# A change to a kernel

A Trainium2 kernel in Tile. Each change is traced through the code before it is run; then its result is given, and at the end why.

## The inputs

From the reference program:

~~~python
D_MODEL = 1024
BATCH = 1
SEQ = 256
DEPTH = 2
N_A = DEPTH // 2
N_B = DEPTH - N_A
CONV_WIDTH = 31
N_HEADS = 8
HEAD_DIM = 64
V_DIM = 2 * HEAD_DIM
QK_WIDTH = 2 * N_HEADS * HEAD_DIM
V_WIDTH = N_HEADS * V_DIM
N_BUCKETS = 32
MAX_DISTANCE = 128
Q_BLOCK = 128
N_EXPERTS = 16
N_GROUPS = 4
EXPERTS_PER_GROUP = N_EXPERTS // N_GROUPS
TOP_K = 2
D_EXPERT = 512
ALPHA = (2.0 * DEPTH) ** 0.25
BETA = (8.0 * DEPTH) ** -0.25
LN_EPS = 1e-5
DEPTH_2 = 1
N_META = 16
SSD_HEAD_DIM = 64
SSD_INNER = D_MODEL
SSD_HEADS = SSD_INNER // SSD_HEAD_DIM
SSD_GROUPS = 2
SSD_STATE = 128
SSD_CONV = 4
CHUNK = 128
SB_HEAD_DIM = 64
SB_WIDTH = D_MODEL
SB_HEADS = SB_WIDTH // SB_HEAD_DIM
MIX_WIDTH = SSD_INNER + SB_WIDTH
D_FF = 256 * ((8 * D_MODEL // 3 + 255) // 256)
FFN_CONV = 3
EPS = 1e-6
XBC_WIDTH = SSD_INNER + 2 * SSD_GROUPS * SSD_STATE
OFF_Z = 0
OFF_XBC = OFF_Z + SSD_INNER
OFF_DT = OFF_XBC + XBC_WIDTH
OFF_Q = OFF_DT + SSD_HEADS
OFF_K = OFF_Q + SB_WIDTH
OFF_V = OFF_K + SB_WIDTH
def setup_inputs(seed=0):
    out = dict(first_inputs(seed))
    for name, value in second_inputs(seed + 1).items():
        if name != "x":
            out[name + "_2"] = value
    return out
def setup_inputs(seed=0):
    import zlib
    import numpy as np
    out = dict(_drawn_inputs(seed))
    spreads = {}
    factors = {'b_subln_g': 2.852, 'ssd_conv_b_2': 6.832, 'ffn_conv_b_2': 8.0}
    for name, (base, spread) in spreads.items():
        noise = np.random.default_rng([zlib.crc32(name.encode()), seed]).standard_normal(out[name].shape)
        drawn = base * np.exp(spread * noise) if base else spread * noise
        out[name] = __import__('jax').numpy.asarray(drawn.astype(out[name].dtype))
    for name, factor in factors.items():
        out[name] = (out[name] * factor).astype(out[name].dtype)
    return out
~~~

## The kernel

This version passes the check below. Parts that the changes do not touch are left out, as marked.

~~~python
import math
from contextlib import ExitStack
import ml_dtypes
import numpy as np
import concourse.bass as bass
import concourse.tile as tile
from concourse import mybir
F32 = mybir.dt.float32
FR = mybir.dt.float32r
BF16 = mybir.dt.bfloat16
I32 = mybir.dt.int32
AF = mybir.ActivationFunctionType
ALU = mybir.AluOpType
AX = mybir.AxisListType
P = 128
D = 1024
KT = D // P
T = 256
TB = T // P
# ... lines 20 to 24 left out
NE = 16
NG = 4
EG = 4
DE = 512
# ... lines 29 to 57 left out
NM = L - M0
# ... lines 59 to 79 left out
def shape_constants():
    i = np.arange(P)
    tie = np.where(np.arange(4)[None, :] < np.arange(4)[:, None], 0.0, np.finfo(np.float32).tiny)
    last = np.ones((P, 3))
    last[:112, 2] = 0.0
    return {
# ... lines 86 to 88 left out
        "e": {"tri": i[:, None] <= i[None, :], "mean": np.full((P, P), 1.0 / D), "ntri": -(i[:, None] >= i[None, :]).astype(np.float32),
              "ones": np.ones((P, P)), "nones": -np.ones((P, P)), "last": last},
# ... lines 91 to 205 left out
class Net:
    LAG = LAGS[0]
    def __init__(self, tc, I, out, dbg=None):
        self.tc = tc
        self.nc = tc.nc
        self.I = I
# ... lines 212 to 215 left out
        self.live = []
# ... lines 217 to 221 left out
        self.held = {}
# ... lines 223 to 228 left out
        self.held[name] = pool.tile(list(src.shape), BF16 if name[-1] == "b" else F32, name=name)
        dma(self.held[name], src)
    def col(self, name, j=0, n=1):
        g, at = COL_AT[name]
        return self.held[f"cols_{g}"][:, at + j:at + j + n]
    def cst(self, name):
        g, at, n = CST_AT[name]
        return self.held[f"cst_{g}"][:, at:at + n]
    def row(self, name, pool, tag, late=False):
        at, n = ROW_AT[name]
# ... lines 239 to 246 left out
    def pool(self, ctx, name, bufs, side="right", **k):
        return ctx.enter_context(self.tc.tile_pool(name=name, bufs=bufs, side=side, reuse_waits="tile", **k))
# ... lines 249 to 273 left out
        t = self.rings[ring].tile([P, 2, 1024], F32, tag="unit", name=f"u_{nm}_{i}")
# ... lines 275 to 282 left out
    def open_ring(self, ctx, ring, n):
        self.flush()
        self.rings[ring] = self.pool(ctx, ring, n, side="left")
        last = min(self.issued + n, len(self.plan))
        while self.issued < last:
# ... lines 288 to 301 left out
    def after(self, ins, prev):
        self.tc.add_manual_dep(ins.ins, prev.ins.name, mybir.DependencyInfo(mybir.DependencyClass.NoSync, mybir.DependencyReason.DATA), reason="order")
        return ins
    def expect(self, label, prev, engines=(mybir.EngineType.PE,)):
# ... lines 306 to 308 left out
        self.tc.add_manual_dep(hint, prev.ins.name, mybir.DependencyInfo(mybir.DependencyClass.NoSync, mybir.DependencyReason.DATA), reason="order")
# ... lines 310 to 318 left out
    def split_half(self, w, s, lo=None, pin=None):
# ... lines 320 to 324 left out
        if pin:
            self.after(c, pin)
# ... lines 327 to 334 left out
    def mm3(self, ps, lh, ll, rh, rl, first, last):
# ... lines 336 to 338 left out
        mm(ps, ll, rh, start=False, stop=last)
# ... lines 340 to 465 left out
    def inject(self, name):
        xs = [self.act.tile([P, D], F32, tag=f"xacc{tb}", name=f"inj_{name}{tb}") for tb in range(TB)]
# ... lines 468 to 473 left out
    def first_loads(self, between=lambda: None):
# ... lines 475 to 478 left out
        between()
# ... lines 480 to 509 left out
    def phase_a(self, late, early, c3):
# ... lines 511 to 536 left out
        def shifted(j):
            w = e2.tile([P, NC, QT], F32, tag="band", name=f"band{j}")
            c = self.col("w_dw", conv_pe.index(j) * NC, NC)
            self.after(nc.gpsimd.tensor_tensor(w, lanes, c.unsqueeze(2).to_broadcast([P, NC, QT]), ALU.mult), glu)
# ... lines 541 to 570 left out
        res = [self.act.tile([P, D], F32, tag=f"xacc{tb}", name=f"res{tb}") for tb in range(TB)]
        n = [self.act.tile([P, D], F32, tag=f"x{tb}", name=f"n{tb}") for tb in range(TB)]
        for j in range(KT):
# ... lines 574 to 586 left out
            if tap:
                self.after(glu, tap)
            for i in range(CONV_RUNS[j]):
                tap = next(taps)
                if i == 0:
                    self.after(tap, glu)
# ... lines 593 to 598 left out
        bp2 = self.row("b_pw2", self.yy, "yl", late=True)
# ... lines 600 to 608 left out
        self.normalize(halves, n, "a", AF.Silu)
# ... lines 610 to 614 left out
        def evac(j, pt):
            s = a2.tile([P, T], F32, tag="sil", name=f"sil{j}")
            nc.scalar.activation(s, pt, AF.Silu, bias=self.col("a_b", j), scale=self.col("a_g", j))
# ... lines 618 to 652 left out
    def mix_rows(self, l, late=True):
        return [self.row(f"mix_{c}{l}", self.yy, t, late) for c, t in (("g", "yh"), ("b", "yl"))]
    def moe(self, l, n, gname, bname, last_rings, rows):
        nc = self.nc
        with ExitStack() as ctx:
            b1 = self.pool(ctx, f"mb1_{l}", 1)
            b2 = self.pool(ctx, f"mb2_{l}", 2)
            self.LAG = LAGS[1]
            self.retire = {r: f"moe{l}" for r in last_rings}
            xacc = n
            xnh, xnl = [], []
            for tb in range(TB):
                xnh.append(self.act.tile([P, D], FR, tag=f"x{tb}", name=f"nh_{l}{tb}"))
                xnl.append(b1.tile([P, D], FR, tag=f"nl{tb}", name=f"nl_{l}{tb}"))
                nc.scalar.activation(xnh[tb], n[tb], AF.Copy)
            g_row, b_row = rows
            x1T = b1.tile([P, KT, T], F32, tag="xe", name=f"x1T{l}")
            def evac(j, pt):
                d = x1T[:, j]
                if j // 2 % 2 == 0:
                    nc.vector.tensor_scalar(d, pt, self.col(gname, j), self.col(bname, j), op0=ALU.mult, op1=ALU.add)
                else:
                    nc.scalar.activation(d, pt, AF.Identity, bias=self.col(bname, j), scale=self.col(gname, j))
            self.to_fm(n, evac, f"x1T{l}")
            lg = self.bank(f"lg{l}")
            for k in range(KT):
                r = slice(32 * (k % 4), 32 * (k % 4) + 32)
                nc.tensor.matmul(lg[r, :T], self.col("router_w", NE * k, 32), x1T[:, k], start=k < 4, stop=k >= 4)
            lgs = b1.tile([P, T], F32, tag="h", name=f"lgs{l}")
            nc.scalar.activation(lgs, lg[:, :T], AF.Copy)
            pa = self.bank(f"aff{l}")
            for tb in range(TB):
                nc.tensor.matmul(pa[:, tb * NE:(tb + 1) * NE], lgs[:, tb * P:(tb + 1) * P], self.col("groups", 0, NE), start=True, stop=True)
            aff = b1.tile([P, TB, NE], F32, name=f"affs{l}")
            nc.scalar.activation(aff, pa[:, :TB * NE].rearrange("p (t e) -> p t e", t=TB), AF.Sigmoid)
            self.warm(W["lg"])
            for tb in range(TB):
                self.tc.keep_in_program_order(nc.vector.tensor_tensor(xnl[tb], n[tb], xnh[tb].bitcast(F32), ALU.subtract))
            idg = b1.tile([P, TB, P + 2 * NE], FR, name=f"idg{l}")
            identr = idg[:, 0, :P]
            nc.gpsimd.tensor_copy(idg[:, :, :P], self.ident.unsqueeze(1).to_broadcast([P, TB, P]))
            posm, nmax, gates = self.route(l, b1, aff)
            gate_hl = idg[:, :, P:].rearrange("p t (e s) -> p t e s", s=2)
            nc.vector.tensor_copy(gate_hl[:, :, :, 0], gates)
            nc.vector.tensor_tensor(gate_hl[:, :, :, 1], gates, gate_hl[:, :, :, 0].bitcast(F32), ALU.subtract)
            sTs = b1.tile([P, 2, TB, P], FR, tag="sT", name=f"sT{l}")
            def select(g):
                st = b1.tile([P, TB, 4, CAP], FR, tag="S", name=f"S{l}{g}")
                for tb in range(TB):
                    nc.vector.tensor_tensor(st[:, tb], self.cst("iota").unsqueeze(1).to_broadcast([P, 4, CAP]),
                                            posm[:, tb, 4 * g:4 * g + 4].unsqueeze(2).to_broadcast([P, 4, CAP]), ALU.is_equal)
                return st
            def gather(g, st, steps=range(KT // 2), xe=None):
                if xe is None:
                    xe = b1.tile([P, KT, 2 * P], F32, tag="xe", name=f"xe{l}{g}")
                for i in steps:
                    px = self.bank(f"px{l}{g}{i}").rearrange("p (k s) -> p k s", k=2)
                    for k in range(2):
                        j = 2 * i + k
                        c = slice(j * P, (j + 1) * P)
                        for tb in range(TB):
                            sel = st[:, tb].rearrange("p e s -> p (e s)")
                            i0 = nc.tensor.matmul(px[:, k], xnh[tb][:, c], sel, start=tb == 0, stop=False)
                            if g:
                                self.after(i0, self.upped)
                            nc.tensor.matmul(px[:, k], xnl[tb][:, c], sel, start=False, stop=tb == TB - 1)
                        if k:
                            nc.scalar.activation(xe[:, j], px[:, k], AF.Identity, bias=self.col(bname, j), scale=self.col(gname, j))
                        else:
                            self.taken = nc.vector.tensor_scalar(xe[:, j], px[:, k], self.col(gname, j), self.col(bname, j), op0=ALU.mult, op1=ALU.add)
                return xe
            def slots(p, st):
                pt = self.bank(f"pst{l}{p}")[:, :TB * (P + 2 * NE)].rearrange("p (t s) -> p t s", t=TB)
                sT = sTs[:, p % 2]
                q = 2 * (p % 2)
                gc = b2.tile([P, 1], F32, tag="gc", name=f"gc{l}{p}")
                for tb in range(TB):
                    nc.tensor.matmul(pt[:, tb], st[:, tb, q:q + 2].rearrange("p e s -> p (e s)"), idg[:, tb], start=True, stop=True)
                nc.vector.tensor_copy(sT, pt[:, :, :P])
                for e in range(2):
                    r = slice(64 * e, 64 * e + 64)
                    at = P + 4 * p + 2 * e
                    nc.vector.tensor_reduce(gc[r], pt[r, :, at:at + 2], AX.XY, ALU.add)
                return sT, gc
            def col2(ps, a, b, ra, rb, first, last):
                nc.tensor.matmul(ps[0:64], a, ra, start=first, stop=last)
# ... lines 739 to 747 stand in the diff
                            k = 4 * h + 2 * s + kk
# ... lines 749 to 756 stand in the diff
                        s = slice(nh * 512, nh * 512 + 512)
                        pin(nc.tensor.matmul(pc, sT[:, tb], yh[:, s], start=not last, stop=False))
                        pin(nc.tensor.matmul(pc, sT[:, tb], yl[:, s], start=False, stop=not last or p == 7))
                        if not last:
                            nc.vector.tensor_tensor(xacc[tb][:, s], pc, xacc[tb][:, s], ALU.add)
            st = select(0)
            self.preload(AF.Silu)
            xe = gather(0, st)
            for tb in range(TB):
                self.after(nc.vector.scalar_tensor_tensor(xacc[tb], n[tb], ALPHA, g_row, op0=ALU.mult, op1=ALU.mult), self.taken)
                nc.vector.scalar_tensor_tensor(xacc[tb], b_row, ALPHA, xacc[tb], op0=ALU.mult, op1=ALU.add)
            prev = sums = None
            def split(tb, high, low, eng):
                xh, xl = [self.act.tile([P, D], FR, tag=t, name=f"x{c}_{l}{tb}") for c, t in (("h", high), ("l", low))]
                nc.scalar.activation(xh, xacc[tb], AF.Copy)
                eng.tensor_tensor(xl, xacc[tb], xh.bitcast(F32), ALU.subtract)
                return xh, xl
            def residual(tb, xh, xl):
                for nh in range(2):
                    s = slice(nh * 512, (nh + 1) * 512)
                    nc.tensor.matmul(sums[tb][nh], identr, xh[:, s], start=True, stop=False)
                    nc.tensor.matmul(sums[tb][nh], identr, xl[:, s], start=False, stop=False)
# ... lines 779 to 795 stand in the diff
                if p % 2 and p < 7:
                    st = select(p // 2 + 1)
                if p == 7:
                    self.preload("natural_log_exp_and_others")
                nc.vector.tensor_tensor(h, h, pu, ALU.mult)
                if p == 0:
                    sg = {0: slots(0, st)}
                elif p % 2 and p < 7:
                    xe = gather(p // 2 + 1, st, range(3 if p == 1 else 4))
                else:
                    combine(*prev, sums, [0])
                pt = self.bank(f"pht{l}{p}").rearrange("p (k s) -> p k s", k=4)
                for k in range(4):
                    nc.tensor.transpose(pt[:, k], h[:, k * P:(k + 1) * P], self.ident)
                hT = b1.tile([P, 4, P], F32, tag="h", name=f"hT{l}{p}")
                nc.scalar.activation(hT[:, 0:2], pt[:, 0:2], AF.Copy)
                nc.vector.tensor_copy(hT[:, 2:4], pt[:, 2:4])
                if p == 0:
                    sg[1] = slots(1, st)
                elif p == 1:
                    gather(1, st, range(3, 4), xe)
                if p > 1:
                    combine(*prev, sums, range(TB) if p % 2 and p < 7 else [1])
                if 0 < p < 7:
                    sg[p + 1] = slots(p + 1, st)
                sT, gc = sg.pop(p)
                py = [self.bank(f"py{l}{p}{nh}") for nh in range(2)]
                for hh in range(2):
                    for kk in range(2):
                        wa, wb = both(12 * p + 8 + 2 * hh + kk, 1)
                        k = 2 * hh + kk
                        for nh in range(2):
                            s = slice(nh * 512, nh * 512 + 512)
                            col2(py[nh], hT[:, k, 0:64], hT[:, k, 64:128], wa[:, 0, s], wb[:, 0, s], k == 0, k == 3)
                yh = self.yy.tile([P, D], FR, tag="yh", name=f"yh{l}{p}")
                yl = self.yy.tile([P, D], FR, tag="yl", name=f"yl{l}{p}")
                for nh in range(2):
                    s = slice(nh * 512, nh * 512 + 512)
                    nc.scalar.activation(yh[:, s], py[nh], AF.Copy, scale=gc)
                    nc.vector.scalar_tensor_tensor(yl[:, s], py[nh], gc, yh[:, s].bitcast(F32), op0=ALU.mult, op1=ALU.subtract)
                prev = (yh, yl, sT, p)
            combine(*prev, sums)
            if f"y{2 * l + 1}0" in self.dbg:
                for tb in range(TB):
                    t = self.act.tile([P, D], F32, tag=f"xacc{tb}", name=f"d_{l}{tb}")
                    for nh in range(2):
                        nc.vector.tensor_copy(t[:, nh * 512:(nh + 1) * 512], sums[tb][nh])
                    self.dump(f"y{2 * l + 1}{tb}", t)
        self.LAG = LAGS[0]
        return [self.act.tile([P, D], F32, tag=f"xacc{tb}", name=f"y_{l}{tb}") for tb in range(TB)], sums
    def rank(self, pool, v, n, name):
        nc = self.nc
        g = v.shape[1]
        vi = v.unsqueeze(2).to_broadcast([P, g, n, n])
        vj = v.unsqueeze(3).to_broadcast([P, g, n, n])
        tie = self.cst("tie").rearrange("p (j i) -> p j i", j=4)[:, :n, :n].unsqueeze(1).to_broadcast([P, g, n, n])
        d = pool.tile([P, g, n, n], F32, tag="h", name=f"rkd_{name}")
        nc.vector.tensor_tensor(d, vi, vj, ALU.subtract)
        nc.vector.tensor_tensor(d, d, tie, ALU.is_ge)
        rk = pool.tile([P, g, n], F32, tag=f"rk{g}", name=f"rk_{name}")
        nc.vector.tensor_reduce(rk, d, AX.X, ALU.add)
        return rk
    def route(self, l, b1, aff):
        nc = self.nc
        t1 = lambda name, shape, dt=F32, tag=None: b1.tile(shape, dt, tag=tag or name, name=f"{name}{l}")
        sel = t1("sel", [P, TB * NG, EG])
        nc.vector.tensor_tensor(sel.rearrange("p (t g) e -> p t (g e)", t=TB), aff, self.rbias.unsqueeze(1).to_broadcast([P, TB, NE]), ALU.add)
        rk = self.rank(b1, sel, EG, f"e{l}")
        top = t1("top", [P, TB * NG, EG])
        nc.vector.scalar_tensor_tensor(sel, rk, 1.5, sel, op0=ALU.is_lt, op1=ALU.mult)
        gs = t1("gs", [P, TB, NG])
        nc.vector.tensor_reduce(gs.rearrange("p t g -> p (t g)"), sel, AX.X, ALU.add)
        nc.vector.tensor_scalar(top, rk, 1.5, None, op0=ALU.is_lt)
        rg = self.rank(b1, gs, NG, f"g{l}")
        mask = t1("mask", [P, TB, NE], tag="sel")
        maskb = t1("maskb", [P, TB, NE], BF16)
        for m in (maskb, mask):
            nc.vector.scalar_tensor_tensor(m.rearrange("p t (g e) -> p (t g) e", g=NG), rg.rearrange("p t g -> p (t g)").unsqueeze(2).to_broadcast([P, TB * NG, EG]),
                                           0.5, top, op0=ALU.is_lt, op1=ALU.mult)
        pp = self.bank(f"pos{l}")
        nc.tensor.matmul(pp[:, 0:16], self.cst("before"), maskb[:, 0], start=True, stop=True)
        nc.tensor.matmul(pp[:, 16:32], self.cst("ones_b"), maskb[:, 0], start=True, stop=False)
        nc.tensor.matmul(pp[:, 16:32], self.cst("before"), maskb[:, 1], start=False, stop=True)
        nc.tensor.matmul(pp[:, 32:48], self.cst("ones_b"), maskb[:, 0], start=True, stop=False)
        nc.tensor.matmul(pp[:, 32:48], self.cst("ones_b"), maskb[:, 1], start=False, stop=True)
        nmf = t1("nmf", [P, 1])
        nc.vector.tensor_reduce(nmf, pp[:, 32:48], AX.X, ALU.max)
        nmax = t1("nmax", [P, 1], I32)
        nc.vector.tensor_copy(nmax, nmf)
        posm = t1("posm", [P, TB, NE])
        nc.vector.scalar_tensor_tensor(posm, pp[:, 0:32].rearrange("p (t e) -> p t e", t=TB), 1.0, mask, op0=ALU.add, op1=ALU.mult)
        self.warm(W["pos"][l])
        gates = t1("gates", [P, TB, NE])
        nc.vector.tensor_tensor(gates, aff, mask, ALU.mult)
        gsum = t1("gsum", [P, TB])
        nc.vector.tensor_reduce(gsum, gates, AX.X, ALU.add)
        nc.vector.reciprocal(gsum, gsum)
        nc.vector.tensor_tensor(gates, gates, gsum.unsqueeze(2).to_broadcast([P, TB, NE]), ALU.mult)
        return posm, nmax, gates
    def overflow(self, l, b1, xnh, xnl, identr, gname, bname, posm, gates, nmax, xacc):
        nc, tc = self.nc, self.tc
# ... lines 897 to 903 stand in the diff
        with tc.If(count > CAP, label=f"over{l}"):
            gov = b1.tile([P, TB, NE], F32, tag="top", name=f"gov{l}")
            nc.vector.scalar_tensor_tensor(gov, posm, CAP + 0.5, gates, op0=ALU.is_gt, op1=ALU.mult)
            for tb in range(TB):
                xT = self.yy.tile([P, D], F32, tag="yl", name="ovx").rearrange("p (k n) -> p k n", k=KT)
                for h in range(2):
                    pt = self.bank("ovt").rearrange("p (k s) -> p k s", k=4)
                    for k in range(4):
                        j = 4 * h + k
                        c = slice(j * P, (j + 1) * P)
                        nc.tensor.matmul(pt[:, k], xnh[tb][:, c], identr, start=True, stop=False)
                        nc.tensor.matmul(pt[:, k], xnl[tb][:, c], identr, start=False, stop=True)
                        nc.vector.tensor_scalar(xT[:, j], pt[:, k], self.col(gname, j), self.col(bname, j), op0=ALU.mult, op1=ALU.add)
                with tc.For_i(0, NE // 2) as p:
                    for s in range(2):
                        pq = []
                        for q in range(2):
                            ps = self.bank(f"ov{q}")
                            for k in range(KT):
                                nc.tensor.matmul(ps, xT[:, k], chunk(p, 4 * q + 2 * (k // 4) + s, k % 4), start=k == 0, stop=k == KT - 1)
                            pq.append(ps)
                        hh = self.yy.tile([P, 2, DE], F32, tag="yh", name="ovh")
                        h, hT = hh[:, 0], hh[:, 1].rearrange("p (k s) -> p k s", k=4)
                        nc.scalar.activation(h, pq[0], AF.Silu)
                        nc.vector.tensor_tensor(h, h, pq[1], ALU.mult)
                        pt = self.bank("ovt").rearrange("p (k s) -> p k s", k=4)
                        for k in range(4):
                            nc.tensor.transpose(pt[:, k], h[:, k * P:(k + 1) * P], self.ident)
                        nc.vector.tensor_copy(hT, pt)
                        for nh in range(2):
                            ps = self.bank("ovy")
                            for k in range(4):
                                nc.tensor.matmul(ps, hT[:, k], chunk(p, 8 + 2 * (k // 2) + s, 2 * (k % 2) + nh), start=k == 0, stop=k == 3)
                            x = xacc[tb][:, nh * 512:(nh + 1) * 512]
                            nc.vector.scalar_tensor_tensor(x, ps, gov[:, tb, s:s + 1], x, op0=ALU.mult, op1=ALU.add)
                    sh = b1.tile([P, NE - 2], F32, tag="sel", name="ovsh")
                    nc.vector.tensor_copy(sh, gov[:, tb, 2:])
                    nc.vector.tensor_copy(gov[:, tb, :NE - 2], sh)
    def attention(self, n, c3):
        nc = self.nc
        late, early = ExitStack(), ExitStack()
        a = self.pool(late, "pcl", 1)
        self.wsp = self.pool(late, "wspc", 3)
        e1 = self.pool(early, "pce", 1)
        if self.vecd is None:
            list(self.rel_bias(e1))
        e2 = self.pool(early, "pce2", 2)
        e4 = self.pool(early, "pce4", 4)
        g_row = self.row("ffn_g0", self.yy, "yh")
        b_row = self.row("ffn_b0", self.yy, "yl")
        top = ExitStack()
        ex = self.pool(top, "pcx", 1)
        xh = ex.tile([P, KT, T], FR, name="cxh")
        xl = ex.tile([P, KT, T], FR, name="cxl")
        def evac(j, pt):
            t = e4.tile([P, 384], F32, tag="e", name=f"xt{j}")[:, :T]
            self.moved = nc.scalar.activation(t, pt, AF.Identity, bias=self.col("ffn_b0", j), scale=self.col("ffn_g0", j))
            nc.vector.tensor_copy(xh[:, j], t)
            (nc.gpsimd if j in (1, 3, 5) else nc.vector).tensor_tensor(xl[:, j], t, xh[:, j].bitcast(F32), ALU.subtract)
        w0 = self.unit("wk", 0)
        ahead = [self.split_half(w0, 0, nc.gpsimd, self.rooted), self.split_half(w0, 1, nc.vector, self.scaled)]
        self.to_fm(n, evac, "x2T")
        first = [(nc.vector, self.moved)]
        lp = self.row("lam", e1, "lam").rearrange("p (a b d) -> p a b d", a=2, b=2)
        lpp = e1.tile([P, 2, 64], F32, name="lpp")
        le = self.tiny.tile([P, 2], F32, tag="le", name="le")
        nlam = e1.tile([P, 1], F32, name="nlam")
        gl = e1.tile([P, 1], F32, name="gl")
        xacc = n
        def dense(nm, u, done):
            w = None if ahead else self.unit(nm, u)
            if nm == "wk":
                pb = self.bank(f"{nm}{u}").rearrange("p (s t) -> p s t", s=2)
            for s in range(2):
                if nm == "wq":
                    pb = {s: self.bank(f"{nm}{u}{s}")[:, :T]}
                wh, wl = [t.rearrange("p (k m) -> p k m", k=KT) for t in (ahead.pop(0) if ahead else self.split_half(w, s, *first.pop() if first else ()))]
                for k in range(KT):
                    self.mm3(pb[:, s] if nm == "wk" else pb[s], wh[:, k], wl[:, k], xh[:, k], xl[:, k], k == 0, k == KT - 1)
                if nm == "wq":
# ... lines 984 to 1095 left out
        for tb in range(TB):
            self.tc.keep_in_program_order(nc.vector.scalar_tensor_tensor(xacc[tb], n[tb], ALPHA, g_row, op0=ALU.mult, op1=ALU.mult))
            nc.vector.scalar_tensor_tensor(xacc[tb], b_row, ALPHA, xacc[tb], op0=ALU.mult, op1=ALU.add)
# ... lines 1099 to 1117 left out
        add = lambda tb, nh, pp: nc.vector.tensor_tensor(
            xacc[tb][:, nh * 512:(nh + 1) * 512], pp, xacc[tb][:, nh * 512:(nh + 1) * 512], ALU.add)
# ... lines 1120 to 1131 left out
        self.norm_rows(xacc, "l1", AF.Sigmoid)
        late.close()
        self.open_ring(c3, "ring4", RING4)
        return xacc
# ... lines 1136 to 1158 left out
    def mixer(self, ctx, n, hT, xih, xil, e1):
# ... lines 1160 to 1168 left out
        def sumsq(name, src, k, last, w):
            sq = s2.tile([P, L], F32, tag="sq", name=f"sq_{name}{k}")[:, :w]
            nc.scalar.activation(sq, src, AF.Square)
            if name == "m" and last:
# ... lines 1173 to 1206 left out
        def dense(done, at=0, n=L, nm="win", rhs=None):
# ... lines 1208 to 1222 left out
        def conv(t, dst):
            def done(pb):
# ... lines 1225 to 1231 left out
                st["silu"] = nc.scalar.activation(dst, pb, AF.Silu)
# ... lines 1233 to 1283 left out
        def ssd_dt2():
# ... lines 1285 to 1296 left out
            v.tensor_tensor(dt, dt, self.cst("last").unsqueeze(2).to_broadcast([P, 3, SH]), ALU.mult)
# ... lines 1298 to 1315 left out
        def ssd_exp():
            st["exp"] = nc.scalar.preload_act_table_set("natural_log_exp_and_others")
            self.after(st["exp"], st["silu"])
# ... lines 1319 to 1351 left out
        prev = [self.act.tile([P, D], F32, tag=f"xacc{c}", name=f"prev{c}") for c in range(2)]
        def states(g):
# ... lines 1354 to 1357 left out
            nc.scalar.activation(prev[0][:, s], ps[0], AF.Copy)
            v3 = lambda t: t.rearrange("p (h d) -> p h d", h=8)
            nc.vector.tensor_tensor(v3(prev[1][:, s]), v3(ps[0]), cdec[:, 8 * g:8 * g + 8].unsqueeze(2).to_broadcast([P, 8, 64]), ALU.mult)
            nc.vector.tensor_tensor(prev[1][:, s], ps[1], prev[1][:, s], ALU.add)
        tiles = [(8, BC[:, 0]), (9, BC[:, 1]), (10, BC[:, 2]), (11, BC[:, 3])] + [(t, xs[:, t]) for t in range(KT)]
# ... lines 1363 to 1407 left out
        def ssd_head(h):
# ... lines 1409 to 1413 left out
            self.after(nc.scalar.activation(E, E, AF.Exp), st["exp"])
            if i == 0:
                yd[j] = self.bank(f"yd{j}")
                for c, (q, w) in enumerate(QC[1:]):
                    mm(yd[j][:, q + YO:q + YO + w], prev[c][:, j * P:(j + 1) * P], BC[:, 2 + g, q + M0:q + M0 + w], start=True, stop=True)
                eA = s2.tile([P, W2], F32, tag="eA", name=f"eA{j}")
                for e in range(2):
                    r = slice(64 * e, 64 * e + 64)
                    self.after(nc.scalar.activation(eA[r], a[r, e, NM - W2:], AF.Exp), st["exp"])
# ... lines 1423 to 1491 left out
        def zdone(j):
            def done(pb):
# ... lines 1494 to 1496 left out
                st["silu"] = nc.scalar.activation(zf, zf, AF.Silu)
# ... lines 1498 to 1523 left out
        dense(late.append, at=M0, n=NM)
        sb_out(KT - 1)
        self.dump("ysb", oh.bitcast(F32))
        self.preload(AF.Silu)
# ... lines 1528 to 1534 left out
        self.after(nc.scalar.preload_act_table_set("natural_log_exp_and_others"), st["silu"])
        self.rsqrt_wide(pmb, rbs, NM, "sb")
        yh, yl = xih[:, :, :NM], xil[:, :, :NM]
        for j in range(KT):
# ... lines 1539 to 1541 left out
            self.tc.keep_in_program_order(nc.scalar.activation(yh[:, j], y[:, j], AF.Copy, scale=self.col("ssd_g", j)))
            nc.vector.scalar_tensor_tensor(yl[:, j], y[:, j], self.col("ssd_g", j), yh[:, j].bitcast(F32), op0=ALU.mult, op1=ALU.subtract)
# ... lines 1544 to 1547 left out
        for j in range(KT):
# ... lines 1549 to 1558 left out
            dense(mdone, n=NM, rhs=(yh, yl), nm="wout")
# ... lines 1560 to 1565 left out
    def ffn(self, hT, mixT, e1):
        nc = self.nc
        with ExitStack() as ctx:
# ... lines 1569 to 1585 left out
            def squares():
                for j in range(KT):
                    sq = f2.tile([P, NM], F32, tag="sq", name=f"sq_f{j}")
                    q = nc.scalar.activation(sq, hT[:, j, M0:], AF.Square)
                    if j == 0:
                        self.after(q, copied)
# ... lines 1592 to 1601 left out
            def halves(js):
                out = []
                for j, s in js:
# ... lines 1605 to 1608 left out
                    out.append((wh, wl, self.bank(f"up{j}{s}")[:, :n], NM - n))
# ... lines 1610 to 1678 left out
            self.after(nc.scalar.preload_act_table_set("natural_log_exp_and_others"), self.gelu)
# ... lines 1680 to 1686 left out
    I = {}
    for name, v in arrays.items():
        I[name] = nc.dram_tensor(f"in_{name}", v.shape, mybir.dt.from_np(v.dtype), kind="ExternalInput").ap()
# ... lines 1690 to 1694 left out
~~~

## The check

Each version is built for the chip and then run in the instruction-level simulator with its race detector on. The run must end, and the outputs must be finite and agree with the reference within bounds. A version can fail by a data race, a semaphore race, a deadlock, NaN or inf, wrong values, a read of memory that it has not written, or a refusal by the build. The simulator fills memory that was never written with NaN and refuses most reads of bytes that still belong to an earlier tile. Tile gives a tile its slot at its first write; tiles of one tag take their slots in the order in which the code first writes them, while other ready work may be reordered; a deadlock over slots is found when the kernel is built.

## Change 1, to the kernel above

~~~diff
--- before.py
+++ after.py
@@ -739,9 +739,11 @@
                 self.upped = nc.tensor.matmul(ps[64:128], b, rb, start=first, stop=last)
             def both(i, k):
                 return [w.rearrange("p (k n) -> p k n", k=k) for w in self.unit(f"moe{l}", i)]
-            def up(p, q, xe, name):
+            def up(p, q, xe, name, between=None):
                 ps = self.bank(f"{name}{l}{p}")
                 for h in range(2):
+                    if h and between:
+                        between()
                     for s in range(2):
                         wa, wb = both(12 * p + 4 * q + 2 * h + s, 2)
                         for kk in range(2):
@@ -749,8 +751,8 @@
                             o = P * (p % 2)
                             col2(ps, xe[:, k, o:o + 64], xe[:, k, o + 64:o + 128], wa[:, kk], wb[:, kk], k == 0, k == KT - 1)
                 return ps
-            def combine(yh, yl, sT, p, last=None, tbs=range(TB)):
-                pin = (lambda ins: self.after(ins, self.upped)) if last and p < 7 or tbs == [0] else lambda ins: None
+            def combine(yh, yl, sT, p, last=None, tbs=range(TB), pinned=False):
+                pin = (lambda ins: self.after(ins, self.upped)) if last and p < 7 or tbs == [0] or pinned else lambda ins: None
                 for tb in tbs:
                     for nh in range(2):
                         pc = last[tb][nh] if last else self.bank(f"pc{l}{p}{tb}{nh}")
@@ -779,17 +781,16 @@
             for p in range(8):
                 if p == 7:
                     parts = split(0, "x0", "x1", nc.gpsimd)
-                pg = up(p, 0, xe, "pg")
+                pg = up(p, 0, xe, "pg", (lambda: combine(*prev, pinned=True)) if p == 1 else None)
                 if p == 7:
                     sums = [[self.bank(f"sum{l}{tb}{nh}") for nh in range(2)] for tb in range(TB)]
                     residual(0, *parts)
                     parts = split(1, "xacc0", "x0", nc.vector)
                 h = b1.tile([P, DE], F32, tag="h", name=f"h{l}{p}")
-                nc.scalar.activation(h, pg, AF.Silu)
                 if p == 1:
                     self.expect(f"over{l}", self.upped)
-                    combine(*prev)
                     self.overflow(l, b1, xnh, xnl, identr, gname, bname, posm, gates, nmax, xacc)
+                nc.scalar.activation(h, pg, AF.Silu)
                 pu = up(p, 1, xe, "pu")
                 if p == 7:
                     residual(1, *parts)
@@ -897,7 +898,7 @@
         units = self.I[f"moe{l}"]
         def chunk(p, i, kk):
             i, kk = i - i % 2 + kk // 2, i % 2 * 2 + kk % 2
-            w = b1.tile([P, DE], F32, tag="S", name="ovw")
+            w = b1.tile([P, DE], F32, tag="ovw", name="ovw")
             nc.sync.dma_start(w, units[bass.ds(p * 12 + i, 1), :, kk * 512:(kk + 1) * 512].rearrange("o p n -> p (o n)"))
             return w
         count = nc.values_load(nmax[0:1, 0:1], min_val=0, max_val=T)
~~~

### Trace

1. The diff, hunk by hunk.
- Hunk 1: `up` gains `between`, called before the `h == 1` half of the K loop. It touches the open group in bank `pg`.
- Hunk 2: `combine` gains `pinned`, which adds an order edge from `self.upped` to its matmuls. It touches banks `pc..` and the TensorE order.
- Hunk 3: at `p == 1`, `combine(*prev)` moves inside `up(1, 0, ...)`. The Silu that writes `h` moves below `expect` and `overflow`. It touches `xacc`, `pg`, `h` (tag "h"), `yh`/`yl` and the `If` block.
- Hunk 4: `w` in `chunk` leaves tag "S" for a new tag "ovw" in `b1` (`bufs=1`), shape `[P, DE]` fp32.

2. Does the moved `combine` read the right operands? The lambda runs during `p == 1`, when `prev = (yh, yl, sT, 0)` from the end of trip 0. `sT` is `sTs[:, 0]`, written by `slots(0, st)` in trip 0. The next writer of that half is `sg[2] = slots(2, st)`, late in trip 1, after this read. `xacc[tb]` was scaled before the loop. All operands are written before the new position. The call count is also unchanged: trip 0's result is combined once, and in trip 1 `if p > 1` is false.

3. Does the interleaving break the accumulation in `pg`? In trip 1, `h == 0` issues k = 0..3, with `start` at k = 0 on partitions 0:64 and 64:128. Then come 8 matmuls into `pc{l}000`, `001`, `010`, `011`, each pair `start=True` then `stop=True`, and then k = 4..7. The Trainium skill, "PSUM — Partial Sum Buffer", states that a first matmul clears the written-bits only in the bank that holds its output. `ps` is still live, and two live tiles do not share a bank, so the bits of `pg` survive and k = 4 adds. In the passing code `pg` was taken first and the four `pc` banks after it as well, so the order of `self.bank` calls is the same. The body of `bank` is left out.

4. Can the pin close a cycle? `self.upped` at the call is the k = 3 matmul on `ps[64:128]`, earlier in program order on the same engine. The edge points backward, and k = 3 needs nothing from `combine`. The `pc` banks are freed by `tensor_tensor(xacc.., pc, xacc..)` on VectorE, which needs only `pc` and `xacc`. With `pg` held, one further bank is enough for them to rotate. `expect` now receives the k = 7 matmul, as it did before, since `combine` never sets `upped`. No cycle arises.

5. Slots around the moved Silu. Tile `h{l}1` is created before the `If` and first written by the Silu, which stands after it in the code. Does anything in the block use tag "h"? Inside `overflow`, `h` is a view of `hh`, tag "yh" in `self.yy`. The `b1` tags used there are "top", "sel" and now "ovw". The previous holder of "h", `hT{l}0`, was last read by the `py` matmuls of trip 0. So the slot is free when `activation(h, pg, AF.Silu)` writes it, and the multiply by `pu` follows it.

6. Slots of `yy` inside the block. `ovx` takes "yl" and `ovh` takes "yh". Their earlier holders, `yh{l}0` and `yl{l}0`, are last read by `combine`, which still precedes the block in the code. Those slots are released in time.

7. PSUM across the block. `pg` is now written before the `If`, and its read stands after it in the code. Inside, `ov0` and `ov1` are live together until `tensor_tensor(h, h, pq[1])`. Then `ovt` is live until the copy to `hT`, and then `ovy` one at a time. So inside, no more than 2 need to be live together. If `bank` names slots round-robin, the block's allocations (2 `ovt`, then 5 per `s`, so 12 per `tb`) would come round to the slot of `pg` and wait for a reader placed after the block. The lines of `bank` and the PSUM pool are left out, so this stays a possible deadlock at build and is not shown. The written-bits do not matter here, as the group in `pg` has ended and ScalarE reads the data.

8. The new tag's space. `DE = 512` fp32 is 2048 bytes per partition. Tag "S" stays, because `select` uses it: `[P, TB, 4, CAP]` with `e s` spanning `2 * P`, so CAP = 64, and 2·4·64·4 = 2048 bytes. So `w` fitted exactly into the "S" slot at no cost, and the new tag adds a full 2048 bytes to `b1`.

9. The known contents of `b1`, per partition:
- `nl0`, `nl1`: 8192 bytes
- "xe": 8·256·4 = 8192 bytes
- "h": 2048 bytes
- `idg`: 2·160·4 = 1280 bytes
- "sT": 2·2·128·4 = 2048 bytes
- "S": 2048 bytes
- routing tiles: about 1 KiB

That is roughly 24.8 KB before the change and 26.9 KB after it. `self.act` has tags `x0`, `x1`, `xacc0` and `xacc1` at 4096 bytes each, and `yy` has two tags of 4096 bytes. Each ring unit `[P, 2, 1024]` fp32 is 8192 bytes. The Trainium skill, "SBUF — State Buffer", gives about 208 KiB usable per partition. The ring depths, such as `RING4`, and the held constants are left out, so the total cannot be formed.

10. What the printed lines show of the margin. The kernel shares tags in many places: `lgs` and `rkd` use "h", `mask` uses "sel", `x1T` uses "xe", `gov` uses "top", and gain and bias rows borrow "yh" and "yl". The weight rings take the left side in steps of 8 KiB. A margin above 2 KiB is therefore open to doubt, and both MoE layers must have it. This is a possible refusal for space.

11. Was the retag needed, and is it legal? `st` from `select(0)` is last read by `slots(1, st)` in trip 0, and `select(1)` follows the block, so "S" was free there. Under "ovw" each `w` is written by `nc.sync.dma_start` before its one matmul reads it, and the single slot is released after each read. The dtypes match on both sides of the DMA, and the indices are unchanged.

12. ScalarE neighbours. The Silu now follows the block in the code, and the block's activations are also Silu, so the table set is the same on both paths. The preload of "natural_log_exp_and_others" sits at `p == 7`, outside this change.

13. Weighing. Values, ordering and SBUF slot order close on printed lines in steps 2 to 6, 11 and 12. Two risks remain, both met at build: 2048 more bytes in `b1`, and `pg` held across the `If`. Neither is established by the printed lines. Of the two, the space refusal would be met first and is the larger risk. The riskiest new access is the `start=True` matmul into `pc` within the open `pg` group, and it is closed by `pc = ... self.bank(f"pc{l}{p}{tb}{nh}")`, a tile separate from the live `ps`. With no fault shown, the forecast is a pass by a narrow margin.

Verdict before the run: it passes the check (chance of passing: 52 in 100).

### Result

The version passed the check. It also gave the right result on a Trainium2 chip.

## Why change 1 passed

A near version deadlocked:

~~~text
DeadlockException: Deadlock detected!
Tile u_moe0_36_2121 (needed by I-2122, InstDMACopy from kernel.py::282) is waiting for a slot of tag 'unit' of pool 'ring4' (bufs=2); all of that tag's slots are held by u_moe0_17_1335, u_moe0_18_1337.
Tile S02_2397 (needed by I-2398, InstTensorTensor from kernel.py::702) is waiting for a slot of tag 'S' of pool 'mb1_0' (bufs=1); all of that tag's slots are held by S01_2133.
Tile ovx_1659 (needed by I-1656, BassTileConditionalBlock from kernel.py::906) is waiting for a slot of tag 'yl' of pool 'yy' (bufs=1); all of that tag's slots are held by yl00_1610.
[cut]
~~~

From that version to this one:

~~~diff
--- before.py
+++ after.py
@@ -740,7 +740,9 @@
             def both(i, k):
                 return [w.rearrange("p (k n) -> p k n", k=k) for w in self.unit(f"moe{l}", i)]
-            def up(p, q, xe, name):
+            def up(p, q, xe, name, between=None):
                 ps = self.bank(f"{name}{l}{p}")
                 for h in range(2):
+                    if h and between:
+                        between()
                     for s in range(2):
                         wa, wb = both(12 * p + 4 * q + 2 * h + s, 2)
@@ -750,6 +752,6 @@
                             col2(ps, xe[:, k, o:o + 64], xe[:, k, o + 64:o + 128], wa[:, kk], wb[:, kk], k == 0, k == KT - 1)
                 return ps
-            def combine(yh, yl, sT, p, last=None, tbs=range(TB)):
-                pin = (lambda ins: self.after(ins, self.upped)) if last and p < 7 or tbs == [0] else lambda ins: None
+            def combine(yh, yl, sT, p, last=None, tbs=range(TB), pinned=False):
+                pin = (lambda ins: self.after(ins, self.upped)) if last and p < 7 or tbs == [0] or pinned else lambda ins: None
                 for tb in tbs:
                     for nh in range(2):
@@ -780,5 +782,5 @@
                 if p == 7:
                     parts = split(0, "x0", "x1", nc.gpsimd)
-                pg = up(p, 0, xe, "pg")
+                pg = up(p, 0, xe, "pg", (lambda: combine(*prev, pinned=True)) if p == 1 else None)
                 if p == 7:
                     sums = [[self.bank(f"sum{l}{tb}{nh}") for nh in range(2)] for tb in range(TB)]
@@ -786,11 +788,8 @@
                     parts = split(1, "xacc0", "x0", nc.vector)
                 h = b1.tile([P, DE], F32, tag="h", name=f"h{l}{p}")
-                if p != 1:
-                    nc.scalar.activation(h, pg, AF.Silu)
-                else:
+                if p == 1:
                     self.expect(f"over{l}", self.upped)
                     self.overflow(l, b1, xnh, xnl, identr, gname, bname, posm, gates, nmax, xacc)
-                    nc.scalar.activation(h, pg, AF.Silu)
-                    combine(*prev)
+                nc.scalar.activation(h, pg, AF.Silu)
                 pu = up(p, 1, xe, "pu")
                 if p == 7:
~~~

The most fragile place is the slot hand-over in pool `yy` at `p == 1`. The message shows `bufs=1` for tag 'yl'. Inside the `If` block, `xT = self.yy.tile([P, D], F32, tag="yl", name="ovx")` needs that single slot. Its holder is `yl00`, written in trip 0, and its last readers are the `combine` matmuls on `yl[:, s]`.

The rule comes from the code and the message: a slot passes on only after the holder's last reader, and the conditional block as a whole waits for the slot.

The near version placed `combine(*prev)` after `self.overflow(...)`. Its matmuls, the last readers of `yl00`, then stand after the block in the code, while the block waits for the slot that they release. Its VectorE adds into `xacc` also follow the block's updates of `xacc`. The printed lines do not show which edge keeps the matmuls from running ahead of the block, since `bank` is left out and the message is cut. The message names this wait: `ovx_1659`, needed by I-1656, waits on 'yl' held by `yl00_1610`. The waits of `u_moe0_36_2121` and `S02_2397` likely queue behind the stalled block. The deadlock was found at build, so no program existed.

The passing version calls `up(p, 0, xe, "pg", (lambda: combine(*prev, pinned=True)) if p == 1 else None)`, so `combine` is issued before the block, as in the original kernel. Its `start=True` matmuls write the separate `pc` banks. The Trainium skill, "PSUM — Partial Sum Buffer", limits the clearing of written-bits to the output's own bank, so the open `pg` group survives.

The trace in hindsight. Step 6 decided it: `combine`, the last reader of `yh{l}0` and `yl{l}0`, still precedes the block, which is the order the near version broke.

The pass settles both open doubts: `pg`, whose read stands after the `If` in the code (step 7), caused no slot deadlock, and the 2048 bytes of "ovw" fit in both layers (steps 8 to 10). Step 13 ranked space as the larger risk and named the `pc` matmul as riskiest, while the failure that was run lay in the 'yl' slot.

Steps 3 and 7 rested on the left-out `bank`. Step 8 inferred CAP = 64 from shapes. Step 9 lacked the ring depths, and step 10 was a guess from tag sharing.

To carry over. When code moves across a `tc.If` block, list each `bufs=1` tag that the block allocates and check that the last reader of that tag's earlier tile is still issued before the block.
